# A change to a kernel

A Trainium2 kernel in raw Bass. Each change is traced through the code before it is run; then its result is given, and at the end why.

## The inputs

From the reference program:

~~~python
D_MODEL = 1024
BATCH = 1
SEQ = 256
DEPTH = 2
GRID_W = 64
CTX_LEN = 256
HEAD_DIM = 64
N_HEADS_A = 8
N_KV_A = 2
N_HEADS_B = 8
N_KV_B = 2
N_HEADS_N = 8
BRANCH_WIDTH = 8 * HEAD_DIM
N_BRANCHES = 3
Q_BLOCK = 128
WINDOW = 128
NA_ROWS = 8
NA_COLS = 16
ROPE_THETA = 10000.0
N_EXPERTS = 16
N_GROUPS = 4
EXPERTS_PER_GROUP = N_EXPERTS // N_GROUPS
TOP_K = 2
D_FF_EXPERT = 512
EPS = 1e-6
NEG_INF = -1e30
ATTN_SCALE = HEAD_DIM ** -0.5
IN_SPLITS = (N_HEADS_A * HEAD_DIM, N_KV_A * HEAD_DIM, N_KV_A * HEAD_DIM,
             N_HEADS_B * HEAD_DIM, N_KV_B * HEAD_DIM, N_KV_B * HEAD_DIM,
             N_HEADS_N * HEAD_DIM, N_HEADS_N * HEAD_DIM, N_HEADS_N * HEAD_DIM,
             N_BRANCHES * D_MODEL)
IN_COLS = sum(IN_SPLITS)
IN_OFFSETS = tuple(int(o) for o in np.cumsum(IN_SPLITS)[:-1])
kernel_name = 'hybrid_dit_parallel_attn_moe'
_drawn_inputs = setup_inputs
def setup_inputs(seed: int = 0) -> dict:
    key = jax.random.key(seed)
    ks = jax.random.split(key, 24)
    def nrm(k, shape, s):
        return jax.random.normal(k, shape, jnp.float32) * s
    return {
        'x': nrm(ks[0], (BATCH, SEQ, D_MODEL), 1.0),
        'c': nrm(ks[1], (BATCH, D_MODEL), 1.0),
        'ctx': nrm(ks[2], (BATCH, CTX_LEN, D_MODEL), 1.0),
        'c_ctx': nrm(ks[3], (D_MODEL,), 1.0),
        'w_mod': nrm(ks[4], (DEPTH, D_MODEL, 6 * D_MODEL), 0.5 * D_MODEL ** -0.5),
        'b_mod': nrm(ks[5], (DEPTH, 6 * D_MODEL), 0.02),
        'norm1': 1.0 + nrm(ks[6], (DEPTH, D_MODEL), 0.1),
        'norm2': 1.0 + nrm(ks[7], (DEPTH, D_MODEL), 0.1),
        'w_in': nrm(ks[8], (DEPTH, D_MODEL, IN_COLS), D_MODEL ** -0.5),
        'q_norm_a': 1.0 + nrm(ks[9], (DEPTH, HEAD_DIM), 0.1),
        'k_norm_a': 1.0 + nrm(ks[10], (DEPTH, HEAD_DIM), 0.1),
        'sink_b': nrm(ks[11], (DEPTH, N_HEADS_B), 1.0),
        'rpb_n': nrm(ks[12], (DEPTH, N_HEADS_N, 2 * NA_ROWS - 1, 2 * NA_COLS - 1), 0.5),
        'w_branch': nrm(ks[13], (DEPTH, N_BRANCHES, BRANCH_WIDTH, D_MODEL), BRANCH_WIDTH ** -0.5),
        'w_out': nrm(ks[14], (DEPTH, D_MODEL, D_MODEL), D_MODEL ** -0.5),
        'w_router': nrm(ks[15], (D_MODEL, N_EXPERTS), D_MODEL ** -0.5),
        'router_bias': nrm(ks[16], (N_EXPERTS,), 0.01),
        'w_e_gate': nrm(ks[17], (DEPTH, N_EXPERTS, D_MODEL, D_FF_EXPERT), D_MODEL ** -0.5),
        'w_e_up': nrm(ks[18], (DEPTH, N_EXPERTS, D_MODEL, D_FF_EXPERT), D_MODEL ** -0.5),
        'w_e_down': nrm(ks[19], (DEPTH, N_EXPERTS, D_FF_EXPERT, D_MODEL), D_FF_EXPERT ** -0.5),
        'final_norm': 1.0 + nrm(ks[20], (D_MODEL,), 0.1),
    }
def setup_inputs(seed=0):
    import zlib
    import numpy as np
    out = dict(_drawn_inputs(seed))
    spreads = {}
    factors = {'q_norm_a': 5.666, 'k_norm_a': 3.109, 'sink_b': 8.0}
    for name, (base, spread) in spreads.items():
        noise = np.random.default_rng([zlib.crc32(name.encode()), seed]).standard_normal(out[name].shape)
        drawn = base * np.exp(spread * noise) if base else spread * noise
        out[name] = jnp.asarray(drawn.astype(out[name].dtype))
    for name, factor in factors.items():
        out[name] = (out[name] * factor).astype(out[name].dtype)
    return out
~~~

## The kernel

This version passes the check below. Parts that the changes do not touch are left out, as marked.

~~~python
from contextlib import ExitStack
import concourse.bass as bass
from concourse import mybir
F32 = mybir.dt.float32
F16 = mybir.dt.float16
BF16 = mybir.dt.bfloat16
I32 = mybir.dt.int32
ALU = mybir.AluOpType
ACT = mybir.ActivationFunctionType
AX = mybir.AxisListType.X
P = 128
D = 1024
KD = D // P
L = 2
SEQ, CTX = 256, 256
NT = (SEQ + CTX) // P
NLAT = SEQ // P
DH = 64
H = 8
NB = 3
BW = H * DH
GRID_W = 64
CW = 512
NE = 16
NBIAS = 4
NPROB = 6
HALF = P // 2
# ... lines 28 to 30 left out
CAP = P
PASS = NE * CAP
# ... lines 33 to 40 stand in the diff
NEG = -1e30
A, B, N = range(NB)
# ... lines 43 to 47 left out
T_ROPES = T_ROPEC + NLAT * DH
T_IOTA = T_ROPES + NLAT * DH
# ... lines 50 to 52 left out
T_COLS = T_EPS + 1
# ... lines 54 to 56 left out
H_PRE = 0
H_ONE = H_PRE + P
H_TOK = H_ONE + P
H_COLS = H_TOK + NT
# ... lines 61 to 63 left out
    nq = len(queries(l))
# ... lines 65 to 69 left out
def head(b, j, side):
    return 2 * j + side if b == N else 4 * side + j
NAT = [sum(sum(u != "vn" for u, _ in proj_jobs(x)) for x in range(l + 1)) for l in range(L)]
def biased(b, t):
# ... lines 74 to 81 stand in the diff
    return sum(len(jobs(x)) for x in range(l))
# ... lines 83 to 87 left out
    return sum(CAP if full_rows(l, i) else HALF for i in range(q))
def fulls(n):
    return sum(full_rows(*divmod(i, NE)) for i in range(n))
def y_stores(l, q):
    return sum(1 if full_rows(*divmod(i, NE)) else 2 for i in range(NE * l + q + 1) if i % 2 == q % 2)
def stored_before(l, q):
    return y_stores(l, q) - (1 if full_rows(l, q) else 2)
# ... lines 95 to 101 stand in the diff
    i, nq = 0, len(queries(l))
    for n in range(NB):
        uses.append(((f"wb{n}", l), 1000 + i + 2 * nq - 1))
# ... lines 105 to 115 stand in the diff
    total, last, done = [0] * SLOTS, [None] * SLOTS, [-SLOTS] * SLOTS
    for l in range(L):
        order, late = [], set()
        for key, end in unit_uses(l):
            slot = min(range(SLOTS), key=lambda s: (done[s], s))
# ... lines 121 to 134 left out
def build(nc, t_in, out):
    x, c, ctx_in, c_ctx = t_in["x"], t_in["c"], t_in["ctx"], t_in["c_ctx"]
    sections, landed, held, place = plan_units()
    mod_d = nc.dram_tensor("mod_d", [L, 2, 6 * D], F32, kind="Internal").ap()
# ... lines 139 to 141 left out
    with ExitStack() as es:
        def sb(name, shape, dt=F32):
            return es.enter_context(nc.sbuf_tensor(name + "_sb", shape, dt))
        def sem(name):
            return es.enter_context(nc.semaphore(name))
        ring = sb("ring", [P, SLOTS, KD, CW])
        X = sb("X", [P, NT, D])
        HT = sb("HT", [P, KD, NT * P])
        QR = sb("QR", [P, NB * 4 * NT * P])
        KR = sb("KR", [P, 6 * D])
        MB = sb("MB", [P, 4 * D])
        WK = sb("WK", [P, 2 * D])
        tab = sb("tab", [P, T_COLS])
        tabh = sb("tabh", [P, H_COLS], F16)
# ... lines 156 to 166 left out
        cT = sb("cT", [P, KD, 2])
# ... lines 168 to 177 left out
        slot_i = sb("slot_i", [P, 2, NT], I32)
        order = sb("order", [P, NE], I32)
# ... lines 180 to 185 stand in the diff
        WR = [ring[:, s] for s in range(SLOTS)]
# ... lines 187 to 198 left out
        r_pair = MB[:, 512:512 + NT * NG * 6].rearrange("p (g k) -> p g k", k=6)
        r_g, r_gk = (MB[:, 640 + NT * NG * i:640 + NT * NG * (i + 1)].rearrange("p (t g) -> p t g", t=NT)
# ... lines 201 to 206 stand in the diff
        hn_a, rope1, rope2, hsq = (MB[:, 512 * i:512 * i + 512] for i in range(2, 6))
# ... lines 208 to 212 left out
        sg = [WK[:, 512 * i:512 * i + 512] for i in range(2)]
        wtmp = [WK[:, 1024 + 512 * i:1536 + 512 * i] for i in range(2)]
# ... lines 215 to 232 stand in the diff
        yd = [KR[:, D * i:D * i + D] for i in range(2)]
        sp_oh = QR[:, 5632:5632 + NT * 64].bitcast(F16).rearrange("p (t n) -> p t n", t=NT)
        HTf = HT[:, :, :].rearrange("p a b -> p (a b)")
        ygat = [[W[:, D * (2 * i + k):D * (2 * i + k) + D] for k in range(2)] for W in (HTf, QR) for i in range(2)]
        w_in_slot = [sem(f"w_in_slot{s}") for s in range(SLOTS)]
        tab_in = sem("tab_in")
        const_in = sem("const_in")
# ... lines 240 to 246 stand in the diff
        cT_ready = sem("cT_ready")
        mod_mm = sem("mod_mm")
        mod_row = sem("mod_row")
        mod_store = [sem(f"mod_store{i}") for i in range(4)]
# ... lines 251 to 254 left out
        dve_step = sem("dve_step")
# ... lines 256 to 278 left out
        branch_mm = sem("branch_mm")
        sig_ready = sem("sig_ready")
        merged = sem("merged")
        y_tr = sem("y_tr")
# ... lines 283 to 288 left out
        pos_mm = sem("pos_mm")
# ... lines 290 to 295 stand in the diff
        hg_tr = sem("hg_tr")
# ... lines 297 to 302 left out
        eaT_copied = sem("eaT_copied")
# ... lines 304 to 310 left out
        sp = [{n: sem(f"sp{l}_{n}") for n in (
            "onehot", "idx_mm", "idx", "pad", "rows_in", "w_in", "hg_tr", "hgT", "up_mm", "silu", "a", "a_tr", "aT",
# ... lines 313 to 319 stand in the diff
                n = NE * l + NE - 1 + s // 3
                return done, n * (2 if s % 3 == 2 else 1)
# ... lines 322 to 326 left out
            if name.startswith("g"):
                n, half = int(name[1]), int(name[2])
# ... lines 329 to 334 left out
        block = es.enter_context(nc.Block())
        @block.sync
        def _(eng):
# ... lines 338 to 393 left out
            for l in range(L):
# ... lines 395 to 418 left out
                with eng.If(most > CAP):
# ... lines 420 to 422 left out
                    with eng.Fori(0, NT - 1) as r:
                        with eng.Fori(0, NE) as e:
                            n = r * NE + e
                            eng.wait_ge(q["onehot"], n + 1)
                            for j in range(3):
                                dst = wdown[2] if j == 2 else WR[j]
                                eng.dma_start(dst, expert_source(l, e, j)).then_inc(q["w_in"], 16)
                    eng.wait_ge(q["w_in"], 48 * NE * (NT - 1))
                    eng.wait_ge(q["stored"], 16 * NE * (NT - 1))
# ... lines 432 to 448 stand in the diff
            def load_modb(l, first):
                for s in range(2):
# ... lines 451 to 458 stand in the diff
            dma(rbias[:, :], t_in["router_bias"].unsqueeze(0).broadcast_to([P, NE])).then_inc(const_in, 16)
            dma(wr[:, :, :], t_in["w_router"].rearrange("(k p) e -> p k e", p=P)).then_inc(const_in, 16)
# ... lines 461 to 464 left out
            for l in range(L):
                nq = len(queries(l))
                M0, M = before(att_pairs, l), len(att_pairs(l))
                for i, name in enumerate(("q_norm_a", "k_norm_a")):
                    dma(gq[:, i], t_in[name][l].unsqueeze(0).broadcast_to([P, DH])).then_inc(gq_in, 16)
# ... lines 470 to 473 left out
                dma(hs_d[l][0:first_row(l, NE)].rearrange("(c p) d -> c p d", p=HALF), some).then_inc(rows_set, 16)
                for n in range(NLAT * H):
                    i = n % NBIAS
                    eng.wait_ge(bias_in[i], 32 * ((l * NLAT * H + n) // NBIAS + 1))
# ... lines 478 to 503 stand in the diff
                eng.wait_ge(slot_ready, l + 1)
                for t in range(nq):
                    for k in range(2):
                        eng.indirect_dma_start(hs_d[l], bass.IndirectOffsetOnAxis(ap=slot_i[:, k, t:t + 1], axis=0),
                                               h2n[t], None).then_inc(rows_put, 16)
                eng.wait_ge(rows_put, 32 * (NT * l + nq))
# ... lines 510 to 529 stand in the diff
                    if q + 3 < NE:
                        load_rows(q + 3)
# ... lines 532 to 534 left out
                    if full_rows(l, q):
                        dma(y_d[l][first_row(l, q):first_row(l, q) + CAP], yd[q % 2]).then_inc(y_out[q % 2], 16)
                    else:
                        for half in range(2):
                            rows = slice(first_row(l, q), first_row(l, q) + HALF)
                            dma(y_d[l][rows, CW * half:CW * half + CW],
                                yd[q % 2][HALF * half:HALF * half + HALF, 0:CW]).then_inc(y_out[q % 2], 16)
# ... lines 542 to 551 left out
                with eng.If(most > CAP):
                    q = sp[l]
                    with eng.Fori(0, NT - 1) as r:
                        with eng.Fori(0, NE) as e:
# ... lines 556 to 563 left out
                            row = r * PASS + e * CAP + first_row(l, NE)
                            dma(y_d[l][bass.ds(row, CAP)], yd[0]).then_inc(q["stored"], 16)
                            eng.wait_ge(q["stored"], 16 * (n + 1))
# ... lines 567 to 575 stand in the diff
                dma(out[0, P * t:P * t + P], hn[t % 2]).then_inc(out_store, 16)
            eng.wait_ge(out_store, 16 * NLAT)
        @block.scalar
        def _(eng):
# ... lines 580 to 582 left out
            eng.dma_start(tab[:, :], t_in["tab"]).then_inc(tab_in, 16)
# ... lines 584 to 586 left out
            act(cT[:, :, :].rearrange("p k s -> p s k"), c_raw, ACT.Silu).then_inc(cT_ready, 1)
# ... lines 588 to 606 left out
            for l in range(L):
# ... lines 608 to 618 left out
                if l == 0:
                    for i in range(2 * FIRST):
                        j, strm = divmod(i, 2)
                        part, half = divmod(j, 2)
# ... lines 623 to 625 left out
                for t in range(NT - 1 if l else 0, NT):
# ... lines 627 to 633 stand in the diff
                    nonlocal n_nat
# ... lines 635 to 637 left out
                    if u == "kvab":
                        dst = KR[:, 0:1024].rearrange("p (j n) -> p j n", j=2)[:, :, cols]
                        act(dst, src[:, 0:2], ACT.Copy).then_inc(nat_copied, 1)
                    else:
                        dst = kT[N] if u == "kn" else qT["abn".index(u[1])]
                        act(dst[:, :, cols], src, ACT.Copy).then_inc(nat_copied, 1)
# ... lines 644 to 766 left out
                with eng.If(most > CAP):
# ... lines 768 to 770 left out
                    with eng.Fori(0, (NT - 1) * NE) as n:
                        eng.wait_ge(q["hg_tr"], n + 1)
                        for g in range(2):
                            src = bank[6 + g][:, :].rearrange("p (k q) -> p k q", k=4)
                            act(hgT[0][:, 4 * g:4 * g + 4], src, ACT.Copy).then_inc(q["hgT"], 1)
# ... lines 776 to 781 left out
        def _(eng):
            tt, ts, stt = eng.tensor_tensor, eng.tensor_scalar, eng.scalar_tensor_tensor
            steps = [0]
            def link(ins):
# ... lines 786 to 813 stand in the diff
                nonlocal n_norm
# ... lines 815 to 817 left out
            def modulated(t, dst):
# ... lines 819 to 823 left out
                link(stt(dst, X[:, t], rstd[:, t:t + 1], modb[:, s, 0], ALU.mult, ALU.mult))
# ... lines 825 to 832 stand in the diff
            eng.wait_ge(tab_in, 16)
            for l in range(L):
# ... lines 835 to 838 left out
                def normed(pb, k, gain, scale_in_root):
# ... lines 840 to 842 left out
                    if scale_in_root:
                        ts(hss[:, 0:k], hss[:, 0:k], DH * EPS, None, ALU.add).then_inc(hms_done, 1)
# ... lines 845 to 916 left out
                for s in range(M + 1):
                    if s < M:
# ... lines 919 to 923 left out
                        for side in range(2):
# ... lines 925 to 945 left out
                            ts(nm, m1, -1.0, None, ALU.mult).then_inc(nm_ready, 1)
                    d = s - 1
                    if 0 <= d < M:
# ... lines 949 to 954 left out
                        for side in range(2):
# ... lines 956 to 962 stand in the diff
                    y = Y[:, t, CW * half:CW * half + CW]
                    if n == 0:
                        tt(y, sg[i % 2], bank[2 + i % 2][:, :], ALU.mult).then_inc(merged, 1)
# ... lines 966 to 973 stand in the diff
                    n = before(out_jobs, l) + i
# ... lines 975 to 977 left out
                    made = bank[i % 3][:, :]
                    link(tt(made, made, gout[:, s, cols], ALU.mult))
                    tt(X[:, t, cols], X[:, t, cols], made, ALU.add).then_inc(x_att, 1)
# ... lines 981 to 984 left out
                eng.wait_ge(x_att, before(out_jobs, l) + 2 * nq)
# ... lines 986 to 1010 left out
                for k, o in enumerate((o1, o2)):
# ... lines 1012 to 1015 left out
                    link(tt(o, key, bc(m, NE), ALU.is_equal))
                    if k == 0:
# ... lines 1018 to 1025 stand in the diff
                first = bank[1][:, 0:nq * NE].rearrange("p (t e) -> p t e", t=nq)
                held_by = bank[1][:, nq * NE:nq * NE + NE]
                free = NE - 2
                more, rank_of = r_more[:, 0:free, 0:free], r_rank[:, 2:NE]
                square = [P, free, free]
# ... lines 1031 to 1036 stand in the diff
                link(eng.tensor_reduce(rank_of, more, AX, ALU.add))
                ts(r_light[:, 2:NE], rank_of, float(HEAVY[l]), None, ALU.is_ge)
# ... lines 1039 to 1072 left out
                ts(order[:, 2:NE], r_num[:, 2:NE], 1.0 / CAP, None, ALU.mult).then_inc(order_ready, 1)
# ... lines 1074 to 1081 left out
                link(eng.reciprocal(m2, m))
# ... lines 1083 to 1091 stand in the diff
                    eng.wait_ge(eu_mm, n + 1)
# ... lines 1093 to 1096 left out
                    else:
                        tt(ea[0:HALF], esg[0:HALF], bank[0][0:HALF, :], ALU.mult).then_inc(ea_ready, 1)
# ... lines 1099 to 1119 left out
                with eng.If(most > CAP):
# ... lines 1121 to 1123 left out
                    with eng.Fori(0, NT - 1) as r:
                        ts(posm[:, 0:nq], posm[:, 0:nq], -float(CAP), None, ALU.add).then_inc(q["step"], 1)
                        with eng.Fori(0, NE) as e:
# ... lines 1127 to 1140 left out
                            eng.tensor_copy(yd[0][:, CW:D], bank[5][:, :]).then_inc(q["y"], 1)
                            eng.wait_ge(q["stored"], 16 * n + 16)
                eng.wait_ge(gout_in, 32 * (2 * l + 2))
                def add_experts(t):
# ... lines 1145 to 1149 left out
                    tt(X[:, t], X[:, t], y0, ALU.add).then_inc(x_moe, 1)
# ... lines 1151 to 1166 stand in the diff
                        add_experts(t)
            eng.wait_ge(const_in, 96)
            for t in range(NLAT):
                inverse_root(t)
                stt(hn[t], X[:, t], rstd[:, t:t + 1], modb[:, 0, 0], ALU.mult, ALU.mult).then_inc(hn_ready, 1)
        @block.tensor
        def _(eng):
            mm = eng.matmul
            def arrived(key):
                slot, n = landed[key]
                eng.wait_ge(w_in_slot[slot], n)
                return slot
# ... lines 1179 to 1185 left out
            def transpose_h(t, src=hn):
# ... lines 1187 to 1190 left out
                for g in range(2):
# ... lines 1192 to 1205 stand in the diff
            def spread_row(j):
                eng.wait_ge(mod_row, j + 1)
                for strm in range(2):
# ... lines 1209 to 1215 stand in the diff
                if j == 0:
# ... lines 1217 to 1220 left out
            eng.wait_ge(row_copied, 2 * FIRST)
            n_nat, n_v, n_all_att = 0, 0, 0
            for l in range(L):
# ... lines 1224 to 1237 left out
                for j, (u, t) in enumerate(jobs):
                    slot = arrived((u, l))
                    if j < NT:
                        if j == 1:
                            transpose_h(1)
                        if j == 2:
# ... lines 1244 to 1250 stand in the diff
                        vs = sum(x[0] in ("vn", "kvab") for x in past)
# ... lines 1252 to 1267 left out
                for s in range(M + 3):
# ... lines 1269 to 1279 left out
                    if 0 <= d < M:
# ... lines 1281 to 1287 left out
                        for k in ks:
                            for side in range(2):
# ... lines 1290 to 1292 left out
                                dst = bank[5 + g % 2][DH * side:DH * side + DH, P * j:P * j + P]
# ... lines 1294 to 1296 left out
                    if 0 <= d < M:
# ... lines 1298 to 1301 left out
                        for side in range(2):
                            eng.wait_ge(p_norm, 2 * p + side + 1)
                            for k in ks:
                                ins = mm(bank[3 + side][:, P * k:P * k + P],
                                         probs[(2 * p + side) % NPROB][:, P * k:P * k + P], ident,
# ... lines 1307 to 1312 stand in the diff
                    if i >= 2:
# ... lines 1314 to 1318 left out
                    for k in range(4):
# ... lines 1320 to 1327 stand in the diff
                        eng.wait_ge(y_copied, 2 * (NT * l + t - 1))
                    for g in range(2):
                        ins = transposes(Y[:, t, CW * g:CW * g + CW], bank[4 + 2 * (t % 2) + g], 4)
                    ins.then_inc(y_tr, 1)
# ... lines 1332 to 1337 left out
                for i, (t, half) in enumerate(out_jobs(l)):
                    slot = arrived((f"wo{half}", l))
                    eng.wait_ge(y_copied, 2 * (NT * l + t + 1))
                    if i >= 3:
                        eng.wait_ge(x_att, before(out_jobs, l) + i - 2)
# ... lines 1343 to 1352 left out
                transpose_h(nq - 1, h2n)
# ... lines 1354 to 1361 stand in the diff
                    for t2 in range(t + 1):
                        mm(bank[1][:, NE * t:NE * t + NE], ones if t2 < t else tabh[:, H_PRE:H_PRE + P],
                           selh[:, t2], start=(t2 == 0), stop=(t2 == t))
# ... lines 1365 to 1373 stand in the diff
                def rows_of(src, q, dst, count):
                    if full_rows(l, q):
                        return transposes(src, dst, count)
                    for k in range(count):
                        ins = mm(dst[:, HALF * k:HALF * k + HALF], src[0:HALF, P * k:P * k + P],
                                 ident[0:HALF, 0:HALF], start=True, stop=True, is_transpose=True)
# ... lines 1380 to 1388 stand in the diff
                    else:
                        ins = rows_of(hg[q % 2], q, bank[6], KD)
                    ins.then_inc(hg_tr, 1)
                def weights(q, j):
                    slot = place[l][3 * (q % 2) + j]
                    eng.wait_ge(w_in_slot[slot], base[slot] + 16 * (q // 2 + 1))
# ... lines 1395 to 1462 left out
                with eng.If(most > CAP):
# ... lines 1464 to 1466 left out
                    with eng.Fori(0, (NT - 1) * NE) as n:
# ... lines 1468 to 1476 left out
                        eng.wait_ge(q["hgT"], 2 * n + 2)
# ... lines 1478 to 1485 left out
                        for half in range(2):
                            for k in range(4):
                                ins = mm(bank[4 + half][:, :], eaT[:, k], wdown[2][:, k, CW * half:CW * half + CW],
# ... lines 1489 to 1498 stand in the diff
    masks = np.zeros((P, M_COLS), mybir.dt.np(BF16))
    tab[:, T_IDENT:T_IDENT + P] = np.eye(P)
    tok = np.arange(SEQ)
    half = DH // 2
# ... lines 1503 to 1521 left out
    tabh = np.zeros((P, H_COLS), np.float16)
# ... lines 1523 to 1536 left out
    t_in = {k: nc.dram_tensor(k, v.shape, mybir.dt.from_np(v.dtype), kind="ExternalInput").ap()
            for k, v in arrays.items()}
# ... lines 1539 to 1541 left out
~~~

## The check

Each version is built for the chip and then run in the instruction-level simulator with its race detector on. The run must end, and the outputs must be finite and agree with the reference within bounds. A version can fail by a data race, a semaphore race, a deadlock, NaN or inf, wrong values, a read of memory that it has not written, or a refusal by the build. The simulator fills memory that was never written with NaN and refuses most reads of bytes that still belong to an earlier tile.

## Change 1, to the kernel above

~~~diff
--- before.py
+++ after.py
@@ -33,8 +33,6 @@
 NMOD = 6 * D // CW
 RING = (0, 1, 3, 4, 2, 5)
 FIRST = 4
-MOD_GAP = 8
-MOD_BANK = (0, 1, 2, 3, 4, 5, 4, 5, 4, 5, 4, 5, 0, 4, 5, 0, 4, 5, 3, 4, 0, 1, 2, 3)
 SLOTS = 6
 UNIT = KD * CW
 EPS = 1e-6
@@ -74,8 +72,15 @@
     return b == B or (b == N and t < NLAT)
 def merge_jobs(l):
     return [(n, half, t) for n in range(NB) for half in range(2) for t in queries(l)]
-def mods_after(l, i):
-    return [FIRST + i // 2] if l == 0 and i % 2 and i // 2 < NMOD - FIRST else []
+def half_mods(l):
+    if l == 0:
+        return [(0, j, s) for j in range(FIRST, NMOD) for s in range(2)] + [(1, j, s) for j in range(FIRST) for s in range(2)]
+    return [(1, j, 0) for j in range(FIRST, NMOD)]
+def late_mods(l):
+    steps = {}
+    for i, (lm, j, _) in enumerate(half_mods(l)):
+        steps.setdefault((lm, j), []).append(i)
+    return [(lm, j, i[0], i[-1]) for (lm, j), i in steps.items()]
 def stored(l, j):
     return NMOD * l + j - FIRST
 def before(jobs, l):
@@ -95,7 +100,7 @@
 def out_jobs(l):
     return [(t, half) for t in queries(l) for half in range(2)]
 def unit_uses(l):
-    uses, n = [(("mod", l, j), j - FIRST) for j in (range(MOD_GAP, NMOD) if l else range(FIRST))], 0
+    uses, n = [(("mod", 0, j), j - FIRST) for j in range(FIRST if l == 0 else 0)], 0
     for u, tiles in proj_units(l):
         n += tiles
         uses.append(((u, l), n))
@@ -105,11 +110,9 @@
         for half in range(2):
             uses.append(((f"g{n}{half}", l), 1000 + i + nq - 1))
             for t in queries(l):
-                uses += [(("mod", l, j), 1000 + i) for j in mods_after(l, i)]
+                uses += [(("mod", lm, j), 1000 + end) for lm, j, first, end in late_mods(l) if first == i]
                 i += 1
     uses += [((f"wo{half}", l), 2000 + half) for half in range(2)]
-    if l == 0:
-        uses += [(("mod", 1, j), 3000 + j) for j in range(MOD_GAP)]
     return uses
 def plan_units():
     sections, landed, held, place = [], {}, {}, []
@@ -180,6 +183,7 @@
         sp_idx = sb("sp_idx", [P, 1], I32)
         sp_pad = sb("sp_pad", [P, 1])
         cnt = sb("cnt", [P, 1])
+        unit = sb("unit", [P, 3])
         flag = sb("flag", [P, 1], I32)
         bank = [es.enter_context(nc.psum_tensor(f"bank{i}", [P, CW], F32)) for i in range(8)]
         ident = tab[:, T_IDENT:T_IDENT + P]
@@ -201,6 +205,8 @@
                      for i in range(2))
         r_num, r_base, r_light, r_move, r_row, r_rank = (MB[:, 1024 + NE * i:1040 + NE * i] for i in range(6))
         r_more = MB[:, 1280:1280 + NE * NE].rearrange("p (a b) -> p a b", a=NE)
+        pick01 = MB[:, 2 * D:2 * D + 2 * NT * P].rearrange("p (e t j) -> p e t j", e=2, t=NT)
+        r_pick = MB[:, 1792:1792 + 2 * NT].rearrange("p (t e) -> p t e", t=NT)
         r_two = MB[:, 1536:1536 + 2 * NT * NE].rearrange("p (k t e) -> p k t e", k=2, t=NT)
         slotf = MB[:, 704:704 + 2 * NT].rearrange("p (k t) -> p k t", k=2)
         nat = [MB[:, 512 * i:512 * i + 512] for i in range(2)]
@@ -215,18 +221,29 @@
         junk = [[MB[:, D * t:D * t + D] for t in range(NT)],
                 [WK[:, D * (t % 2):D * (t % 2) + D] for t in range(NT)],
                 [QR[:, 4 * D:5 * D], QR[:, 5 * D:6 * D], KR[:, 0:D], KR[:, D:2 * D]]]
-        bmod = [QR[0:2, CW * j:CW * j + CW] for j in range(FIRST)] +\
-               [MB[0:2, CW * j:CW * j + CW] for j in range(NMOD - FIRST)] +\
-               [QR[0:2, 4 * D + CW * j:4 * D + CW * j + CW] for j in range(4)] +\
-               [KR[0:2, CW * j:CW * j + CW] for j in range(4)] + [WK[0:2, CW * j:CW * j + CW] for j in range(4)]
-        nrow = [[KR[0:2, 2 * D:3 * D], KR[0:2, 4 * D:5 * D]], [KR[0:2, 2 * D:3 * D]] * 2]
-        mrow = [KR[0:2, c0:c0 + CW] for c0 in (3 * D, 3 * D + CW, D, D + CW)]
-        mrow0 = mrow + [KR[0:2, 5 * D + CW * (j % 2):5 * D + CW * (j % 2) + CW] for j in range(FIRST, NMOD)]
-        mrow1 = [HT[0:2, j, :] for j in range(MOD_GAP)] + [mrow[j % 2] for j in range(MOD_GAP, NMOD)]
+        def bias_row(l, j):
+            if l == 0 and j < FIRST:
+                return QR[0:2, CW * j:CW * j + CW]
+            if l == 1 and j < FIRST:
+                return QR[0:2, 2 * D + CW * j:2 * D + CW * j + CW]
+            if j < NMOD - 2:
+                return MB[0:2, D + CW * (j - FIRST):D + CW * (j - FIRST) + CW]
+            return QR[0:2, CW * (j - NMOD + 2):CW * (j - NMOD + 2) + CW]
+        def mod_out(l, j):
+            if l == 0 and j < FIRST:
+                return KR[0:2, 3 * D + CW * j:3 * D + CW * j + CW] if j < 2 else KR[0:2, CW * j:CW * j + CW]
+            if l == 1 and j < FIRST:
+                return MB[0:2, D + CW * j:D + CW * j + CW]
+            return KR[0:2, 5 * D + CW * (j % 2):5 * D + CW * (j % 2) + CW]
+        def norm_row(l, i):
+            if i == 1:
+                return KR[0:2, 4 * D:5 * D]
+            return QR[0:2, D:2 * D] if l else KR[0:2, 2 * D:3 * D]
+        acc = [MB[:, CW * i:CW * i + CW] for i in range(2)]
         c_raw = HT[:, 0, 0:2 * KD].rearrange("p (s k) -> p s k", s=2)
         h2n = [QR[:, D * t:D * t + D] for t in range(NT)]
         hg = [QR[:, D * i:D * i + D] for i in range(2)]
-        hgT = [QR[:, 2 * D + D * i:3 * D + D * i].rearrange("p (k n) -> p k n", k=KD) for i in range(2)]
+        hgT = [HT[:, 2 * i:2 * i + 2].rearrange("p a (b n) -> p (a b) n", b=4) for i in range(2)]
         esg = QR[:, 4096:4608]
         ea = QR[:, 4608:5120]
         eaT = QR[:, 5120:5632].rearrange("p (k n) -> p k n", k=4)
@@ -240,7 +257,10 @@
         x_in = sem("x_in")
         ctx_in_x = sem("ctx_in_x")
         c_in = sem("c_in")
-        bmod_in = [sem(f"bmod_in{l}") for l in range(L)]
+        bmod_in = sem("bmod_in")
+        late_in = [[sem(f"late_in{l}_{i}") for i in range(3)] for l in range(L)]
+        acc_ready = sem("acc_ready")
+        acc_used = sem("acc_used")
         gq_in = sem("gq_in")
         row_mm = sem("row_mm")
         row_copied = sem("row_copied")
@@ -290,6 +310,7 @@
         slot_ready = sem("slot_ready")
         order_ready = sem("order_ready")
         rows_put = sem("rows_put")
+        pick_ready = sem("pick_ready")
         rows_set = sem("rows_set")
         flag_ready = sem("flag_ready")
         hg_in = [sem(f"hg_in{i}") for i in range(2)]
@@ -313,7 +334,12 @@
             "down_mm", "y", "stored", "step")} for l in range(L)]
         def releases(key):
             if key[0] == "mod":
-                return mod_mm, 2 * (NMOD * key[1] + key[2] + 1)
+                _, l, j = key
+                if l == 0 and j < FIRST:
+                    return mod_mm, 2 * (j + 1)
+                phase = 1 if l and j >= FIRST else 0
+                return acc_ready, before(half_mods, phase) + 1 + next(
+                    end for *block, first, end in late_mods(phase) if block == [l, j])
             if key[0] == "expert":
                 _, l, s = key
                 done = (eg_mm, eu_mm, ed_mm)[s % 3]
@@ -432,17 +458,14 @@
         @block.gpsimd
         def _(eng):
             dma = eng.dma_start
-            def load_bmod(l, dst, first):
+            def load_bmod(l, dst, first, done):
                 n = dst.shape[-1]
-                dma(dst, t_in["b_mod"][l, CW * first:CW * first + n].unsqueeze(0).broadcast_to([2, n]))\
-                    .then_inc(bmod_in[l], 16)
-            def load_norm(l, i):
-                dma(nrow[l][i], t_in[("norm1", "norm2")[i]][l].unsqueeze(0).broadcast_to([2, D]))\
-                    .then_inc(bmod_in[l], 16)
+                dma(dst, t_in["b_mod"][l, CW * first:CW * first + n].unsqueeze(0).broadcast_to([2, n])).then_inc(done, 16)
+            def load_norm(l, i, done):
+                dma(norm_row(l, i), t_in[("norm1", "norm2")[i]][l].unsqueeze(0).broadcast_to([2, D])).then_inc(done, 16)
             def store_mod(l, j):
-                i = NMOD * l + j
-                eng.wait_ge(mod_row, i + 1)
-                dma(mod_d[l, :, CW * j:CW * j + CW], mrow1[j] if l else mrow0[j]).then_inc(mod_store[stored(l, j) % 4], 16)
+                eng.wait_ge(mod_row, NMOD * l + j + 1)
+                dma(mod_d[l, :, CW * j:CW * j + CW], mod_out(l, j)).then_inc(mod_store[stored(l, j) % 4], 16)
             def mod_stored(count):
                 for i in range(4):
                     eng.wait_ge(mod_store[i], 4 * (count - FIRST))
@@ -451,8 +474,8 @@
                     for a, part in ((0, first + 1), (1, first)):
                         dma(modb[:, s, a], mod_d[l, s, part * D:(part + 1) * D].unsqueeze(0).broadcast_to([P, D]))\
                             .then_inc(modb_in, 16)
-            load_bmod(0, QR[0:2, 0:2 * D], 0)
-            load_norm(0, 0)
+            load_bmod(0, QR[0:2, 0:2 * D], 0, bmod_in)
+            load_norm(0, 0, bmod_in)
             dma(masks[:, :], t_in["masks"]).then_inc(const_in, 16)
             dma(tabh[:, :], t_in["tabh"]).then_inc(const_in, 16)
             dma(sink[:, :, :], t_in["sink_b"].unsqueeze(0).broadcast_to([P, L, H])).then_inc(const_in, 16)
@@ -478,26 +501,31 @@
                     eng.tensor_tensor(bias[i], bias[i], masks[:, M_COLWIN:M_COLWIN + SEQ],
                                       ALU.add).then_inc(bias_ready, 1)
                 eng.wait_ge(pv_mm, M0 + M)
+                load_bmod(l, MB[0:2, D:4 * D], FIRST, late_in[l][0])
+                load_norm(l, 1, late_in[l][0])
+                G0 = before(merge_jobs, l)
+                eng.wait_ge(branch_mm, G0 + 2 * nq)
+                load_bmod(l, QR[0:2, 0:D], NMOD - 2, late_in[l][1])
                 if l == 0:
-                    load_bmod(0, MB[0:2, 0:4 * D], FIRST)
-                    load_norm(0, 1)
+                    load_norm(1, 0, late_in[0][1])
+                    for j in range(FIRST, NMOD - 1):
+                        store_mod(0, j)
+                    eng.wait_ge(branch_mm, G0 + 4 * nq)
+                    load_bmod(1, QR[0:2, 2 * D:4 * D], 0, late_in[0][2])
+                    store_mod(0, NMOD - 1)
+                    for j in range(FIRST):
+                        store_mod(1, j)
+                else:
                     for j in range(FIRST, NMOD):
-                        store_mod(0, j)
-                mod_stored(NMOD * (l + 1))
+                        store_mod(1, j)
+                mod_stored(2 * NMOD if l else NMOD + FIRST)
                 load_gout(l, 2)
                 load_modb(l, 3)
-                if l == 0:
-                    eng.wait_ge(y_tr, nq)
-                    load_bmod(1, QR[0:2, 4 * D:6 * D], 0)
-                    load_bmod(1, KR[0:2, 0:2 * D], 4)
-                    load_norm(1, 0)
                 for t in range(nq):
                     eng.wait_ge(hn_ready, NT * (2 * l + 1) + t + 1)
                     dma(h2_d[l][P * t:P * t + P], h2n[t]).then_inc(h2_store[t % 2], 16)
                 eng.wait_ge(x_att, before(out_jobs, l) + 2 * nq)
                 load_gout(l, 5)
-                if l == 0:
-                    store_mod(1, 0)
                 for i in range(2):
                     eng.wait_ge(h2_store[i], 8 * (NT * l + nq))
                 eng.wait_ge(rows_set, 16 * (l + 1))
@@ -510,20 +538,12 @@
                 def load_rows(q):
                     n = NE * l + q
                     rows = CAP if full_rows(l, q) else HALF
-                    if n >= 2:
-                        eng.wait_ge(hg_tr, n - 1)
+                    if q >= 2:
+                        eng.wait_ge(hg_tr, n if q == 2 else n - 1)
                     dma(hg[q % 2][0:rows], hs_d[l][first_row(l, q):first_row(l, q) + rows]).then_inc(hg_in[q % 2], 16)
-                load_rows(0)
-                load_rows(1)
                 if l == 0:
-                    for j in range(1, 5):
-                        store_mod(1, j)
-                    load_norm(1, 1)
-                    for j in range(5, MOD_GAP):
-                        store_mod(1, j)
                     eng.wait_ge(flag_ready, 1)
-                    load_bmod(1, WK[0:2, 0:2 * D], MOD_GAP)
-                    mod_stored(NMOD + MOD_GAP)
+                    eng.wait_ge(hg_tr, 2)
                     load_modb(1, 0)
                 load_rows(2)
                 for q in range(NE):
@@ -567,9 +587,6 @@
                     gather_outputs(y_d[l])
                 with eng.If(most <= CAP):
                     gather_outputs(y_d[l][0:first_row(l, NE)])
-                if l == 0:
-                    for j in range(MOD_GAP, NMOD):
-                        store_mod(1, j)
             dma(modb[:, 0, 0], t_in["final_norm"].unsqueeze(0).broadcast_to([P, D])).then_inc(const_in, 16)
             for t in range(NLAT):
                 eng.wait_ge(hn_ready, NT * 3 + NLAT + t + 1)
@@ -627,7 +644,7 @@
                     copy_h(NT * 2 * l + t, t)
                 if l:
                     for i in range(4):
-                        eng.wait_ge(mod_store[i], 4 * (2 * NMOD - FIRST))
+                        eng.wait_ge(mod_store[i], 4 * NMOD)
                 jobs = proj_jobs(l)
                 late = []
                 def copy_nat(u, t):
@@ -786,28 +803,47 @@
                 ins.then_inc(dve_step, 1)
                 steps[0] += 1
                 eng.wait_ge(dve_step, steps[0])
-            def mod_rows(i):
-                l, j = divmod(i, NMOD)
+            def finish_row(l, j, row):
+                part, half = divmod(j, 2)
+                if part in (1, 4):
+                    gain = norm_row(l, part // 4)[:, CW * half:CW * half + CW]
+                    link(row)
+                    stt(mod_out(l, j), mod_out(l, j), 1.0, gain, ALU.add, ALU.mult).then_inc(mod_row, 1)
+                else:
+                    row.then_inc(mod_row, 1)
+            def first_row_of(j):
                 if j == 0:
-                    eng.wait_ge(bmod_in[l], 16 * (3 if l else 2))
-                if i == FIRST:
-                    eng.wait_ge(bmod_in[l], 16 * 4)
-                if i == NMOD + MOD_GAP:
-                    eng.wait_ge(bmod_in[l], 16 * 5)
-                eng.wait_ge(mod_mm, 2 * (i + 1))
-                if j >= (MOD_GAP if l else FIRST) + 2:
-                    last_use = stored(l, j - 2)
+                    eng.wait_ge(bmod_in, 32)
+                eng.wait_ge(mod_mm, 2 * (j + 1))
+                row = mod_out(0, j)
+                made = [bank[j][HALF * side:HALF * side + 2, :] for side in range(2)]
+                link(tt(row, made[1], bias_row(0, j), ALU.add))
+                finish_row(0, j, tt(row, row, made[0], ALU.add))
+            def half_mod(l, i):
+                lm, j, strm = half_mods(l)[i]
+                n = before(half_mods, l) + i
+                slot, count = landed["mod", lm, j]
+                eng.wait_ge(w_in_slot[slot], count)
+                if n >= 2:
+                    eng.wait_ge(acc_used, n - 1)
+                a = acc[n % 2]
+                link(ts(a, WR[slot][:, 0], cT[:, 0, strm:strm + 1], None, ALU.mult))
+                for k in range(1, KD - 1):
+                    link(stt(a, WR[slot][:, k], cT[:, k, strm:strm + 1], a, ALU.mult, ALU.add))
+                stt(a, WR[slot][:, KD - 1], cT[:, KD - 1, strm:strm + 1], a, ALU.mult, ALU.add).then_inc(acc_ready, 1)
+            def late_rows(l, m):
+                lm, j, first, end = late_mods(l)[m]
+                if m == 0:
+                    eng.wait_ge(late_in[l][0], 32)
+                if j == NMOD - 2:
+                    eng.wait_ge(late_in[l][1], 16 if l else 32)
+                if l == 0 and (lm, j) == (1, 0):
+                    eng.wait_ge(late_in[l][2], 16)
+                eng.wait_ge(acc_used, before(half_mods, l) + end + 1)
+                if lm == l and j >= FIRST + 2:
+                    last_use = stored(lm, j - 2)
                     eng.wait_ge(mod_store[last_use % 4], 16 * (last_use // 4 + 1))
-                row, b = (mrow0, mrow1)[l][j], bmod[i]
-                made = [bank[MOD_BANK[i]][HALF * side:HALF * side + 2, :] for side in range(2)]
-                part, half = divmod(j, 2)
-                link(tt(row, made[1], b, ALU.add))
-                if part in (1, 4):
-                    link(tt(row, row, made[0], ALU.add))
-                    stt(row, row, 1.0, nrow[l][part // 4][:, CW * half:CW * half + CW], ALU.add, ALU.mult)\
-                        .then_inc(mod_row, 1)
-                else:
-                    tt(row, row, made[0], ALU.add).then_inc(mod_row, 1)
+                finish_row(lm, j, tt(mod_out(lm, j), bank[4 + m % 2][0:2, :], bias_row(lm, j), ALU.add))
             n_hn = 0
             n_norm = 0
             def inverse_root(t):
@@ -825,8 +861,8 @@
                 tt(dst, dst, modb[:, s, 1], ALU.add).then_inc(hn_ready, 1)
                 n_hn += 1
             n_hsq, n_nat = 0, 0
-            for i in range(FIRST):
-                mod_rows(i)
+            for j in range(FIRST):
+                first_row_of(j)
             for t in range(NT):
                 eng.wait_ge(row_copied, 2 * FIRST - 1 + t // NLAT)
                 modulated(t, hn[t % 2])
@@ -956,7 +992,17 @@
                             ts(probs[i + side][:, w], probs[i + side][:, w], rcp[:, i + side:i + side + 1], None,
                                ALU.mult).then_inc(p_norm, 1)
                 eng.wait_ge(pv_mm, M0 + M)
+                if l == 0:
+                    eng.tensor_copy(unit[:, 0:1], tabh[:, H_PRE:H_PRE + 1])
+                    eng.tensor_copy(unit[:, 1:2], tabh[:, H_ONE:H_ONE + 1])
+                    eng.tensor_copy(unit[:, 2:3], tabh[:, H_PRE:H_PRE + 1])
+                ends = {end: m for m, (_, _, _, end) in enumerate(late_mods(l))}
+                halves = len(half_mods(l))
                 for i, (n, half, t) in enumerate(merge_jobs(l)):
+                    if i < halves:
+                        half_mod(l, i)
+                    if i - 2 in ends:
+                        late_rows(l, ends[i - 2])
                     i += before(merge_jobs, l)
                     eng.wait_ge(sig_ready, i + 1)
                     eng.wait_ge(branch_mm, i + 1)
@@ -966,8 +1012,9 @@
                     else:
                         link(tt(wtmp[i % 2], sg[i % 2], bank[2 + i % 2][:, :], ALU.mult))
                         tt(y, y, wtmp[i % 2], ALU.add).then_inc(merged, 1)
-                    for j in mods_after(l, i - before(merge_jobs, l)):
-                        mod_rows(NMOD * l + j)
+                for i in range(len(merge_jobs(l)) - 2, halves):
+                    if i in ends:
+                        late_rows(l, ends[i])
                 eng.wait_ge(merged, before(merge_jobs, l) + len(merge_jobs(l)))
                 eng.wait_ge(gout_in, 32 * (2 * l + 1))
                 for i, (t, half) in enumerate(out_jobs(l)):
@@ -1018,8 +1065,6 @@
                         link(stt(sel, o, 2 * NEG, sel, ALU.mult, ALU.add))
                 link(tt(key, o1, o2, ALU.add))
                 eng.tensor_copy(selh[:, 0:nq], key).then_inc(sel_ready, 1)
-                if l == 0:
-                    mod_rows(NMOD)
                 def per_expert(v):
                     return v.unsqueeze(1).broadcast_to(R)
                 ebase = tab[:, T_EBASE:T_EBASE + NE]
@@ -1031,6 +1076,12 @@
                 eng.tensor_copy(r_base[:, 0:2], ebase[:, 0:2])
                 ts(r_light[:, 0:2], ebase[:, 0:2], 0.0, None, ALU.mult)
                 eng.wait_ge(pos_mm, l + 1)
+                link(stt(r_pick[:, 0:nq], first[:, :, 0:2], 1.0, key[:, :, 0:2], ALU.add, ALU.mult))
+                for e in range(2):
+                        wide = [P, nq, P]
+                        stt(pick01[:, e, 0:nq], tab[:, T_IOTA:T_IOTA + P].unsqueeze(1).broadcast_to(wide), 1.0,
+                            r_pick[:, 0:nq, e].unsqueeze(2).broadcast_to(wide), ALU.add, ALU.is_equal)\
+                            .then_inc(pick_ready, 1)
                 link(stt(r_num, held_by, float(NE), tab[:, T_RANK:T_RANK + NE], ALU.mult, ALU.add))
                 link(tt(more, r_num[:, 2:NE].unsqueeze(1).broadcast_to(square),
                         r_num[:, 2:NE].unsqueeze(2).broadcast_to(square), ALU.is_gt))
@@ -1083,9 +1134,6 @@
                 link(tt(r_w[:, 0:nq], r_w[:, 0:nq], bc(m2, 2), ALU.mult))
                 eng.tensor_copy(flag[:, :], cnt[:, :]).then_inc(flag_ready, 1)
                 iota = tab[:, T_IOTA:T_IOTA + P]
-                if l == 0:
-                    for i in range(1, MOD_GAP):
-                        mod_rows(NMOD + i)
                 def gated(q):
                     n = NE * l + q
                     eng.wait_ge(silu_done, n + 1)
@@ -1151,16 +1199,11 @@
                     eng.wait_ge(x_moe, NT * l + t + 1)
                 if l == 0:
                     for t in range(NT):
-                        if t < 2:
-                            mod_rows(NMOD + MOD_GAP + t)
                         add_experts(t)
                         if t == 1:
                             eng.wait_ge(modb_in, 64 * 2)
                         if t:
                             modulated(t - 1, hn[(t - 1) % 2])
-                        if t == 1:
-                            mod_rows(2 * NMOD - 2)
-                            mod_rows(2 * NMOD - 1)
                     modulated(NT - 1, hn[(NT - 1) % 2])
                 else:
                     for t in range(NLAT):
@@ -1192,14 +1235,11 @@
                     ins = transposes(src[t % len(src)][:, CW * g:CW * g + CW], bank[4 + 2 * (t % 2) + g], 4)
                 ins.then_inc(h_tr, 1)
                 n_h += 1
-            def modulation(i):
-                slot, use = arrived(("mod", *divmod(i, NMOD))), MOD_BANK[i]
-                before_it = [k for k in range(i) if MOD_BANK[k] == use]
-                if before_it:
-                    eng.wait_ge(mod_row, before_it[-1] + 1)
+            def modulation(j):
+                slot = arrived(("mod", 0, j))
                 for k in range(KD // 2):
                     for side in range(2):
-                        ins = mm(bank[use][HALF * side:HALF * side + 2, :], cT[:, KD // 2 * side + k, :],
+                        ins = mm(bank[j][HALF * side:HALF * side + 2, :], cT[:, KD // 2 * side + k, :],
                                  WR[slot][:, KD // 2 * side + k], start=(k == 0), stop=(k == KD // 2 - 1))
                         if k == KD // 2 - 1:
                             ins.then_inc(mod_mm, 1)
@@ -1209,7 +1249,7 @@
                     i = 2 * j + strm
                     if i >= 4:
                         eng.wait_ge(row_copied, i - 3)
-                    mm(bank[4 + i % 4][:, :], ident[0:2, strm:strm + 1].broadcast_to([2, P]), mrow0[j],
+                    mm(bank[4 + i % 4][:, :], ident[0:2, strm:strm + 1].broadcast_to([2, P]), mod_out(0, j),
                        start=True, stop=True).then_inc(row_mm, 1)
             for j in range(FIRST):
                 modulation(j)
@@ -1244,7 +1284,8 @@
                             transpose_h(2)
                             transpose_h(3)
                         eng.wait_ge(h_copied, 2 * (NT * 2 * l + t + 1))
-                        eng.wait_ge(mod_row, NMOD * (l + 1) - 3 + j if l else FIRST)
+                        if l == 0:
+                            eng.wait_ge(mod_row, FIRST)
                     if j >= 4:
                         past = jobs[:j - 3]
                         nats = sum(x[0] != "vn" for x in past)
@@ -1307,6 +1348,15 @@
                                          start=True, stop=True, is_transpose=True)
                             ins.then_inc(pt_tr, 1)
                 eng.wait_ge(o_copied, (M0 + M) // (H // 2))
+                def row_sum(i):
+                    m, (lm, j, first, end) = next(x for x in enumerate(late_mods(l)) if x[1][2] <= i <= x[1][3])
+                    strm = half_mods(l)[i][2]
+                    eng.wait_ge(acc_ready, before(half_mods, l) + i + 1)
+                    if i == first and m >= 2:
+                        eng.wait_ge(mod_row, before(late_mods, l) + FIRST + m - 1)
+                    mm(bank[4 + m % 2][0:2, :], unit[:, 1 - strm:3 - strm], acc[(before(half_mods, l) + i) % 2],
+                       start=(i == first), stop=(i == end)).then_inc(acc_used, 1)
+                halves = len(half_mods(l))
                 for i, (n, half, t) in enumerate(merge_jobs(l)):
                     i += before(merge_jobs, l)
                     wb, wg = arrived((f"wb{n}", l)), arrived((f"g{n}{half}", l))
@@ -1320,8 +1370,10 @@
                         ins = mm(bank[2 + i % 2][:, :], qT[n][:, k, P * t:P * t + P],
                                  wdown[wb][:, k, CW * half:CW * half + CW], start=(k == 0), stop=(k == 3))
                     ins.then_inc(branch_mm, 1)
-                    for j in mods_after(l, i - before(merge_jobs, l)):
-                        modulation(NMOD * l + j)
+                    if 0 <= i - before(merge_jobs, l) - 1 < halves:
+                        row_sum(i - before(merge_jobs, l) - 1)
+                if halves == len(merge_jobs(l)):
+                    row_sum(halves - 1)
                 for t in range(nq):
                     eng.wait_ge(merged, before(merge_jobs, l) + len(merge_jobs(l)) - nq + t + 1)
                     if t >= 2:
@@ -1354,8 +1406,6 @@
                 ins = router(nq - 1)
                 eng.wait_ge(x_att, before(out_jobs, l) + 2 * nq)
                 ins.then_inc(router_mm, 1)
-                if l == 0:
-                    modulation(NMOD)
                 eng.wait_ge(sel_ready, l + 1)
                 ones = tabh[:, H_ONE:H_ONE + P]
                 for t in range(nq):
@@ -1365,9 +1415,6 @@
                 for t in range(nq):
                     ins = mm(bank[1][:, NE * nq:NE * nq + NE], ones, selh[:, t], start=(t == 0), stop=(t == nq - 1))
                 ins.then_inc(pos_mm, 1)
-                if l == 0:
-                    for i in range(1, MOD_GAP):
-                        modulation(NMOD + i)
                 base = {s: held[l, s][1] for s in range(SLOTS)}
                 def copies(n):
                     return n + fulls(n)
@@ -1380,9 +1427,17 @@
                     return ins
                 def transpose_rows(q):
                     n = NE * l + q
-                    eng.wait_ge(hg_in[q % 2], 16 * (n // 2 + 1))
                     if n:
                         eng.wait_ge(hgT_copied, copies(n))
+                    if q < 2:
+                        eng.wait_ge(pick_ready, 2 * l + q + 1)
+                        for k in range(KD):
+                            for t in range(nq):
+                                ins = mm(bank[6 + k // 4][:, P * (k % 4):P * (k % 4) + P], h2n[t][:, P * k:P * k + P],
+                                         pick01[:, q, t], start=(t == 0), stop=(t == nq - 1))
+                        ins.then_inc(hg_tr, 1)
+                        return
+                    eng.wait_ge(hg_in[q % 2], 16 * (q // 2 + (NE // 2 - 1) * l))
                     if full_rows(l, q):
                         for g in range(2):
                             ins = transposes(hg[q % 2][:, CW * g:CW * g + CW], bank[6 + g], 4)
@@ -1489,10 +1544,6 @@
                                          start=(k == 0), stop=(k == 3))
                         ins.then_inc(q["down_mm"], 1)
                     eng.wait_ge(q["y"], (NT - 1) * NE)
-                if l == 0:
-                    eng.wait_ge(eaT_copied, NE)
-                    for j in range(MOD_GAP, NMOD):
-                        modulation(NMOD + j)
 def tables():
     import numpy as np
     tab = np.zeros((P, T_COLS), np.float32)
~~~

### Trace

1. The diff, in order.
   - Constants: `MOD_GAP` and `MOD_BANK` go.
   - Helpers: `half_mods` and `late_mods` replace `mods_after`, and `unit_uses` follows them.
   - Buffers: `unit` [P,3], `acc` in MB[0:1024], `pick01` in MB[2048:3072], `r_pick`. `bias_row`, `mod_out` and `norm_row` are placed in MB, QR and KR. `hgT` moves to HT.
   - Semaphores: `bmod_in`, `late_in`, `acc_ready`, `acc_used`, `pick_ready`; `releases` changes.
   - GpSimd: late loads and stores are reordered, and rows 0 and 1 are no longer loaded from `hs_d`.
   - ScalarE: the wait on `mod_store` becomes `4 * NMOD`.
   - VectorE: `first_row_of`, `half_mod` and `late_rows` in the merge loop; picks after `pos_mm`; later `mod_rows` calls removed.
   - TensorE: `modulation` only for j below 4, `row_sum` into banks 4 and 5, picks into banks 6 and 7.

2. Counts. For l=0, nq=4: `merge_jobs` has 3·2·4 = 24 entries. `half_mods` has 16+8 = 24, and `late_mods` has 12 blocks with ends 1, 3, ..., 23. For l=1, nq=2: 12 jobs, 8 halves, 8 blocks with ends 0 to 7. `mod_row` totals 4+12 = 16, then 24. `store_mod(1,4)` waits for 17, which is block 0 of layer 1. The counts agree.

3. Does the `acc` pair recycle safely? `half_mod` n waits `acc_used >= n-1`, so sums 0 to n-2 are read before acc[n%2] is rewritten. First trips: n=2 waits 1. Middle: n=12 waits 11. Last in layer 0: n=23 waits 22, issued by TensorE after branch 22. The merges that branch 22 needs are already made. Closed by that wait.

4. Can VectorE and GpSimd block each other? For j=6 (m=2, end 5) VectorE at i=7 waits `mod_store[0] >= 16`. GpSimd stores j=4 after `branch_mm >= G0 + 8`. Branch 7 runs when `merged` has covered job 5, and job 6 is merged before VectorE stops. So branch 7 issues, `branch_mm` is 8, the store goes out, and the wait is met. In layer 1, j=6 is at i=4 and needs `branch_mm` G0+4, from branch 3. No cycle.

5. Store totals: layer 0 makes 12 stores, 3 per semaphore, 48 = 4·(16−4). Layer 1 brings 20 stores, 80 = 4·(24−4). ScalarE's `4 * NMOD` is 48. Stores for (1,0) to (1,3) may overlap older ones on a semaphore, but the next waits there ask for the whole total of 48, so no partial count is ambiguous.

6. `unit`: column 0 of the prefix table should be zeros and `H_ONE` ones. The table lines are left out. With [0,1,0], `unit[:, 1 - strm:3 - strm]` is [1,0] for stream 0 and [0,1] for stream 1, landing each sum in its row. The copies carry no increment, but later VectorE instructions in that FIFO carry `acc_ready`, and `link` waits lie between. The layer-1 row 1 holds only bias, finite.

7. Picks: `h2n[0]`, `h2n[1]` alias `hg`. `load_rows(2)` waits `hg_tr >= 16l+2`, both picks; q=3 waits the same value, and q=4 waits 16l+3. `hg_in` for q=2 in layer 1 asks for 16·(1+7) = 128, which matches seven loads per parity before it plus one. `hgT` in HT is written only after `hg_tr`, which follows the router matmuls on TensorE. It no longer covers `h2n[2]`. Settled.

8. Bias placement: QR[0:D] and QR[D:2D] are loaded after `branch_mm` G0+2nq, and QR[2D:4D] after G0+4nq, consistent with each branch owning 2048 columns. `mod_out(1,j)` reuses bias rows 4 to 7 that VectorE has already consumed.

9. Banks 4 and 5 during `row_sum`. Block m writes `bank[4 + m % 2][0:2, :]`, and VectorE's `late_rows` reads it. For m ≥ 2 the first sum waits `mod_row >= FIRST + m - 1` in layer 0, so m=11 (bank 5) waits 14, the reading of m=9. Reuse within the blocks is ordered.

10. Who uses banks 4 and 5 next? Straight after the loop and `row_sum(halves - 1)`, TensorE runs `for t in range(nq)`: a wait on `merged`, `if t >= 2` a wait on `y_copied`, then `transposes(Y[:, t, ...], bank[4 + 2 * (t % 2) + g], 4)`. For t=0 the banks are 4 and 5, and the wait is 24−4+0+1 = 21. The `y_copied` wait does not apply.

11. Where are the last readers in layer 0? Blocks m=10 and m=11 are (1,2) and (1,3), with ends 21 and 23.
    - m=10: VectorE at i=23 runs `half_mod(0, 23)`, then `late_rows(0, 10)` reading bank 4, then merge job 23. `merged` already stands at 23 before this.
    - m=11: it is read from bank 5 by the tail loop `range(22, 24)`, after all 24 merges.

12. TensorE side: `row_sum(23)` waits `acc_ready >= 24`, raised by `half_mod(0, 23)`. The next wait, `merged >= 21`, is already satisfied. It then transposes Y tile 0 into banks 4 and 5. Is there any wait on `mod_row` 15 or 16 before those writes? None stands between `row_sum(halves - 1)` and the transposes; that stretch is printed whole. `acc_used` runs from TensorE to VectorE and orders the sums before the reads, not the reads before the transposes.

13. Timing by hand: after `acc_ready` 24, VectorE still has the bank 4 read, a gain step, the job 23 merge and then the bank 5 read. TensorE has one 512-column sum and the transposes. The bank 5 overwrite would probably precede the read of the (1,3) sum. The Trainium skill's PSUM page makes any two engines on one bank and quadrant a collision unless synchronised. Rows 0:2 lie in quadrant 0, which the transposes write.

14. The previous version's layer-0 late reads ended at merge job 15, so `merged >= 21` then covered them. In layer 1 the last late read is at i=9, and t=0 waits 12−2+1 = 11 merges, which covers it. The fault belongs to layer 0 only.

15. Forecast: the write of banks 4 and 5 by the Y transposes against VectorE's reads of blocks 10 and 11 has no ordering on any schedule. The race detector should report it before wrong modulation values reach an output. No earlier deadlock or count fault was found.

Verdict before the run: it fails with a data race (chance of passing: 4 in 100).

### Result

The version failed with a data race.

~~~text
PsumBankConflict: PSUM bank conflict (core 0): PE WRITE(bank4) and the earlier DVE READ(bank4) both use PSUM bank 4, partitions 0-31, and nothing orders them: the earlier instruction is DVE instruction #758 and engine PE is only synchronized with DVE instructions through #757.
Prior Instruction I-4458 : DVE TensorTensor wait:S[acc_used]>=22 out=[dt.float32@MB_sb_set+2048:[[4096, 2], [1, 512]]] in=[dt.float32@bank4_set:[[512, 2], [1, 512]], dt.float32@QR_sb_set+3072:[[6144, 2], [1, 512]]] op=AluOpType.add  update:S[dve_step]++1
Current Instruction I-7889 :  PE Matmult wait:S[merged]>=21 out=[dt.float32@bank4_set:[[512, 128], [1, 128]]] in=[dt.float32@tab_sb_set:[[545, 128], [1, 128]], dt.float32@KR_sb_set:[[6144, 128], [1, 128]]] start_tensor_calc=True stop_tensor_calc=True is_transpose=True tile_size=(128, 128) tile_position=(0, 0) 
~~~

## Trying a fix

Steps 10 to 14 found this. DVE #758, waiting `acc_used` >= 22, is `late_rows` for block m=10, (1,2), reading `bank4`. The PE transpose of Y tile 0, satisfied by `merged` >= 21, writes `bank4`; PE knows DVE only through #757. Block m=11 has the same gap on bank 5.

~~~diff
--- before.py
+++ after.py
@@ -1375,4 +1375,5 @@
                 if halves == len(merge_jobs(l)):
                     row_sum(halves - 1)
+                eng.wait_ge(mod_row, before(late_mods, l) + FIRST + len(late_mods(l)))
                 for t in range(nq):
                     eng.wait_ge(merged, before(merge_jobs, l) + len(merge_jobs(l)) - nq + t + 1)
~~~

The wait asks for 16 in layer 0 and 24 in layer 1, so every late block has been read before the transposes write banks 4 and 5. All sums and branches are already issued, and the late rows need nothing from the transposes, so no cycle is seen. `mod_row` rises only in VectorE order. The remaining risk is a later fault hidden so far: the picks, the moved `hgT`, or a left-out reader of a moved buffer. Chance of passing: 80 in 100.

The patched version passed the check.

The run confirms the wait on `mod_row` before tile 0 and reports no further fault in the simulator; the patched version was not run on a chip. The patch cures the fault. It gives up the overlap of tile 0's transposes with layer 0's last merge, job 23, and the tail read, an order that bank 5 needs. In layer 1 the wait adds nothing, since the wait for `merged` >= 35, the 24 merges of layer 0 and eleven of layer 1, already covers the last late read there.

## Why change 1 failed

A semaphore orders a bank's next writer only if it counts the reader or something after it. Before the change, `merged` did so for these transposes. The PSUM page says the chip does not arbitrate: an overlap in one bank and quadrant raises `PSUM_COLLISION` and damages data, and a transpose finishing first would overwrite the sums. On a chip the modulation values could therefore come out wrong; this version was not run on one.

The trace in hindsight. The forecast of the trace was right. Steps 11 and 12 decided it, and both hold. The message confirms the bank 4 pair; bank 5 is the same pattern and is not named.

Step 6 is false in "The layer-1 row 1 holds only bias". `finish_row` turns part 4 (j=8 and 9) into (bias + 1) times the gain, and blocks (1,0) to (1,3) receive a stream 1 sum. The values remain finite, so the conclusion stands. Step 5 is false in "Layer 1 brings 20 stores": layer 1's own blocks add 8 to the 12 made in layer 0, and 20 is the total, so its figure of 80 holds.

Step 6 also rests on left-out table lines for the zeros and ones. The pass of the patched version settles that doubt for the simulator, along with the store totals and the absence of a deadlock in steps 4 and 5.

To carry over. When work interleaved in a loop is stretched to the loop's last trip, recheck the next user of its PSUM bank: a progress count such as `merged` that covered the earlier last read may now be met before it, so look for a wait that counts the reader's completion or something ordered after it.
